# A change to a kernel

A Trainium2 kernel in raw Bass. Each change is traced through the code before it is run; then its result is given, and at the end why.

## The inputs

From the reference program:

~~~python
D_MODEL = 1024
BATCH = 1
SEQ = 512
DEPTH = 1
ATT_GROUPS = ((128, 1), (512, 4), (2048, 16))
ATT_HEADS_PER_GROUP = 4
ATT_HEADS = ATT_HEADS_PER_GROUP * len(ATT_GROUPS)
ATT_HEAD_DIM = 128
ATT_BLOCK = 128
ATT_W = ATT_HEADS * ATT_HEAD_DIM
ATT_OUT_W = ATT_HEADS_PER_GROUP * ATT_HEAD_DIM
RET_HEADS = 4
RET_QK_DIM = D_MODEL // RET_HEADS
RET_V_DIM = 2 * D_MODEL // RET_HEADS
RET_QK_W = RET_HEADS * RET_QK_DIM
RET_V_W = RET_HEADS * RET_V_DIM
RET_CHUNK = 128
D_FF = 4 * D_MODEL
IN_SPLITS = (ATT_W, ATT_W, ATT_W, RET_QK_W, RET_QK_W, RET_V_W, RET_V_W, D_MODEL, D_MODEL)
IN_W = sum(IN_SPLITS)
EPS = 1e-6
DEPTH_2 = 2
N_A_LAYERS = DEPTH_2 // 2
N_B_LAYERS = DEPTH_2 - N_A_LAYERS
EXPAND = 2
CONV_D = EXPAND * D_MODEL
CONV_WIDTH = 3
N_HEADS = 16
HEAD_DIM = D_MODEL // N_HEADS
N_KV_GROUPS = 4
HEADS_PER_GROUP = N_HEADS // N_KV_GROUPS
ATTN_D = N_HEADS * HEAD_DIM
KV_D = N_KV_GROUPS * HEAD_DIM
N_BRANCH = 3
N_KV_STREAMS = 6
ROT_DIM = HEAD_DIM // 4
N_LOCAL = 2
def setup_inputs(seed=0):
    out = dict(first_inputs(seed))
    for name, value in second_inputs(seed + 1).items():
        if name != "x":
            out[name + "_2"] = value
    return out
def setup_inputs(seed=0):
    import zlib
    import numpy as np
    out = dict(_drawn_inputs(seed))
    spreads = {}
    factors = {'norm1_g': 2.975,
     'q_norm_g': 8.0,
     'k_norm_g': 8.0,
     'ret_gn_g': 7.076,
     'ret_gn_b': 7.146,
     'norm2_g': 2.84,
     'a_norm_2': 21.392,
     'kv_norm_2': 64.0,
     'cmp_pos_k_2': 64.0,
     'cmp_w1_k_2': 27.696,
     'cmp_w2_k_2': 28.568,
     'cmp_pos_v_2': 124.109,
     'b_norm_2': 64.0,
     'final_norm_2': 162.093,
     'w_kv_2': 3.305,
     'cmp_w1_v_2': 8.0,
     'cmp_w2_v_2': 6.757,
     'b_w_in_2': 3.22,
     'b_w_out_2': 3.173}
    for name, (base, spread) in spreads.items():
        noise = np.random.default_rng([zlib.crc32(name.encode()), seed]).standard_normal(out[name].shape)
        drawn = base * np.exp(spread * noise) if base else spread * noise
        out[name] = jnp.asarray(drawn.astype(out[name].dtype))
    for name, factor in factors.items():
        out[name] = (out[name] * factor).astype(out[name].dtype)
    return out
~~~

## The kernel

This version passes the check below. Parts that the changes do not touch are left out, as marked.

~~~python
from contextlib import ExitStack
import numpy as np
import concourse.bass as bass
from concourse import mybir
F32 = mybir.dt.float32
F32R = mybir.dt.float32r
BF16 = mybir.dt.bfloat16
ALU = mybir.AluOpType
ACT = mybir.ActivationFunctionType
AX = mybir.AxisListType.X
S = 512
D = 1024
EPS = 1e-6
BIG = 1e30
NRAW = 3
# ... lines 16 to 19 left out
VECS = {}
_at = 0
for _name, _n in (("norm1_g", 8), ("norm2_g", 8), ("a_norm_2", 8), ("kv_norm_2", 8), ("b_norm_2", 8),
                  ("q_norm_g", 12), ("k_norm_g", 12), ("ret_gn_g", 16), ("ret_gn_b", 16), ("a_conv_w_2", 48),
                  ("cmp_pos_k_2", 32), ("cmp_pos_v_2", 32)):
# ... lines 25 to 27 left out
def constants():
# ... lines 29 to 66 left out
        cm.append(np.where(ok, 0, -BIG).astype(f))
        if qb == 0:
            keep = ok.astype(f)
# ... lines 70 to 98 stand in the diff
    names = [(*key, half) for half in range(2)]
    for half in range(2):
        chunk(names[half], matrix, r0 + half * 512, 4, c0, 512, kind)
    for b in range(4):
        TILES[(*key, b)] = (form, tuple(names), b, 512, 8, xs, freed)
def lay_out():
    for g in range(3):
        for part, off in (("q", 0), ("k", 1536), ("v", 3072)):
# ... lines 107 to 109 left out
        for part, off in (("rq", 4608), ("rk", 5632)):
# ... lines 111 to 139 left out
    for c in range(2):
        chunk(("pa", c), "w_proj_a", 0, 4, c * 512, 512)
        for j in range(4):
            col(("pa", c, j), ("pa", c), j * 128, 4, ("oa",), "out_d")
    for c in range(4):
        chunk(("wo", c), "w_out", 0, 8, c * 256, 256)
# ... lines 146 to 155 stand in the diff
    for c in range(8):
        for n, part in ((1, "c"), (2, "u"), (0, "b"), (3, "z")):
            chunk((part, c), "a_w_in_2", 0, 8, n * 2048 + c * 256, 256)
            for j in range(2):
                col((part, c, j), (part, c), j * 128, 8, ("x", 2), "out_d")
    for c in range(8):
        chunk(("ao", c), "a_w_out_2", 0, 16, c * 128, 128)
        col(("ao", c, 0), ("ao", c), 0, 16, ("cy",), "out_d")
    for part, n in (("ck", 0), ("cv", 1), ("ks", 2), ("kw", 4)):
# ... lines 165 to 168 left out
    for part in "kv":
# ... lines 170 to 173 left out
    for p in range(2):
        for c in range(2):
            chunk(("nq", p, c), "b_w_in_2", p, 8, c, 256, "heads")
            for ii in range(2):
                col(("nq", p, c * 2 + ii), ("nq", p, c), ii * 128, 8, ("x", 4), "out_a")
    for c in range(4):
        chunk(("nz", c), "b_w_in_2", 0, 8, 1072 + c * 256, 256)
        for j in range(2):
            col(("nz", c * 2 + j), ("nz", c), j * 128, 8, ("x", 4), "out_a")
    for c in range(2):
# ... lines 184 to 195 stand in the diff
    for x in range(_wide):
        _held[_next + x] = _c
    _next = (_next + _wide) % 4
# ... lines 199 to 228 stand in the diff
    out = []
    for new in AFTER.get(name, []):
        if new[0] == "seven":
            out.append(("part", *new[1:]))
        elif new in PIECES:
            out += [("w_piece", new, x) for x in range(4)]
        elif name not in LATE and new not in PIECED:
            out.append(("w", NTH[new]))
    return out
# ... lines 238 to 249 left out
    for half in range(2):
# ... lines 251 to 258 left out
def whole(*keys):
# ... lines 260 to 270 left out
    at = ROOT[s]
# ... lines 272 to 277 left out
def skewed(items):
    active, out = [], []
    items = list(items)
    while items or active:
# ... lines 282 to 289 left out
        for a in active:
            parts.append(a.pop(0))
            if a:
                left.append(a)
        active = started + left
        out.append(parts)
# ... lines 296 to 319 stand in the diff
def make_order():
    o = [("warm", i) for i in range(WARM[0])]
# ... lines 322 to 333 left out
        for part in "qk":
# ... lines 335 to 338 left out
        at = len(main)
# ... lines 340 to 397 left out
    main += flat([steps(("nz", f)) for f in range(4)])
# ... lines 399 to 408 left out
    fill = [steps(("nz", f)) for f in range(4, 8)] + [steps_of("bo", 0, b, half) for b in range(3) for half in range(2)]
# ... lines 410 to 538 left out
    key = (name, c, b)
# ... lines 540 to 548 left out
for _p in range(2):
    for _qb in range(4):
        for _ip in range(0, 4, 4 if _qb == 0 else 2):
            for _n in range(2):
                _cnt = (4, 2, 1, 1)[_qb]
                _g = LAST_GROUP[_p, _qb] = (_p, _qb, _n, _ip)
                GROUPS[_g] = []
                FIRST_GROUP.setdefault((_p, _qb), _g)
                for _i in range(_ip, _ip + (4 if _qb == 0 else 2), _cnt):
                    GROUPS[_g].append(len(UNITS))
                    UNITS.append((_p, _qb, _n, _i, _cnt))
# ... lines 560 to 566 stand in the diff
        0: [('warm', 6), ('warm', 24), ('warm', 4), ('warm', 16), ('warm', 23), ('warm', 14), ('warm', 20), ('warm', 11), ('warm', 25), ('warm', 8), ('warm', 1), ('warm', 10), ('warm', 19), ('warm', 7), ('warm', 17), ('turn_x', 0, 0), ('warm', 3), ('warm', 2), ('warm', 21), ('warm', 15), ('warm', 9), ('warm', 26), ('warm', 0), ('warm', 12), ('turn_x', 1, 0), ('turn_x', 0, 1), ('warm', 27), ('warm', 13), ('warm', 5), ('warm', 18), ('warm', 22), ('turn_x', 1, 1)],
        5: [('turn_x', 2, 0)], 6: [('turn_x', 2, 1)], 16: [('turn_x', 2, 3)], 17: [('turn_x', 2, 2)],
        42: [('turn_qk', 'q', 0, 2)], 53: [('turn_qk', 'q', 0, 0)], 61: [('turn_qk', 'q', 0, 3)],
# ... lines 570 to 942 left out
        self.sems, self.at, self.count, self.newest = {}, {}, {}, None
# ... lines 944 to 947 left out
    def tell(self, name, *key, by=1):
        self.count[name] = self.count.get(name, 0) + by
        self.at[name, *key] = self.count[name]
        self.newest = name, self.count[name]
        return self.sem(name), by
    def told(self, name, *key):
        return self.sem(name), self.at[name, *key] if self.counted else 1
# ... lines 955 to 957 left out
        name, value = self.at["end", phase, engine] if self.counted else (next(iter(self.sems)), 1)
# ... lines 959 to 963 left out
    def wait_ge(self, sem, value):
        if self.passed.get(id(sem), 0) < value:
            self.passed[id(sem)] = value
            if self.e is not None:
                self.e.wait_ge(sem, value)
class Counted:
    def then_inc(self, sem, by):
        return self
# ... lines 972 to 976 left out
class Ring:
    def __init__(self, numbers, held):
        self.numbers, self.held, self.n, self.got = numbers, held, 0, {}
    def take(self, key, leaves):
        b = self.numbers[self.n % len(self.numbers)]
        self.n += 1
        self.got[key] = b
        before = self.held.get(b)
        self.held[b] = leaves
        return b, before
# ... lines 987 to 989 left out
def program(nc, ctx, a, out):
    S_ = Signals(nc, ctx)
    tell, told, ended = S_.tell, S_.told, S_.ended
# ... lines 993 to 1006 left out
    xl = sb("xl", [128, 8, S], F32R)
# ... lines 1008 to 1022 left out
    def v_(name, j=None):
        lo, hi = VECS[name]
# ... lines 1025 to 1031 left out
    with ExitStack() as top:
# ... lines 1033 to 1040 left out
        with ExitStack() as mid:
# ... lines 1042 to 1047 left out
            with ExitStack() as ph:
# ... lines 1049 to 1053 left out
                st = sb("st", [128, 4, 48], F32, ph)
# ... lines 1055 to 1068 left out
    with ExitStack() as ph:
        hh = sb("hh", [128, 16, S], F32R, ph)
        hl = sb("hl", [128, 16, S], F32R, ph)
# ... lines 1072 to 1125 left out
    gained = [tmp[2], tmp[3], tmp45[:, 0, :], tmp45[:, 1, :]]
    idb, cab = cb[:, 0:128], cb[:, 128:256]
    Ab = nqu[0][:, :, :].rearrange("p (a b) (c d) -> p a b c d", a=2, c=2)
# ... lines 1129 to 1134 stand in the diff
        if at < 4:
            where = 2 * k + at // 2, slice(at % 2 * 256, at % 2 * 256 + 256)
            return [t[:, where[0], where[1]] for t in (xh, xl)]
        return [t[:, k, (at - 4) * 256:(at - 3) * 256] for t in (xeh, xel)]
    def raw_half(name):
        at = SLOT[PLACE[name]]
        return raw[at // 2][:, at % 2 * 1024:at % 2 * 1024 + 1024]
    def split_half(name):
        at = WSLOT[name]
        return [t[at // 2][:, at % 2 * 1024:at % 2 * 1024 + 1024] for t in (wh, wl)]
    def shot_place(g, piece):
        return {"11": tmp[2 + g % 2], "21": tmp[g % 2], "22": tmp[4], "12": tmp[5]}[piece]
    def piece_before(f, g, piece):
        back = f * 4 + g - (2 if piece in ("11", "21") else 1)
        return (*divmod(back, 4), piece) if back >= 0 else None
    def two(ap):
        return ap.rearrange("p (t q) -> p t q", t=2)
# ... lines 1152 to 1154 left out
    def rs_half(piece):
        T = int(piece[1]) - 1
        return rs[:, T * 256:(T + 1) * 256].unsqueeze(1).broadcast_to([128, 2, 256])
    def h_pieces(f, k):
        return [("hl", f, k // 4, f"{k % 4 // 2 + 1}{T}") for T in (1, 2)]
    held = {}
    rings = {}
    def new_rings():
        held.clear()
# ... lines 1164 to 1171 stand in the diff
    last = {("bo", 1, b) for b in range(4)}
    def ring_of(key):
        return "main_n" if key in late else "main_k" if key in kv_late else "bo" if key in last else "main"
    def bank_of(ring, key):
        return banks[rings[ring].got[key]]
    def tile_bank(key):
        return bank_of(ring_of(key), key)
# ... lines 1179 to 1213 left out
    def xo(b, c=None):
        return oT[:, slice(0, 8) if c is None else slice(4 * c, 4 * c + 4), b * 128:(b + 1) * 128]
# ... lines 1216 to 1219 left out
        return list(GROUPS)[GROUP_AT[G] - 3] if GROUP_AT[G] >= 3 else None
    def x_event(s, k):
        return (("xT", 0, k), ("out_d", ("wo", k // 2, k % 2)), ("out_d", ("down", 1, k, 0)), ("out_d", ("ao", k, 0)))[s]
# ... lines 1223 to 1231 stand in the diff
        r, hi, lo = r[:, 0:m], hi[:, 0:m], lo[:, 0:m]
        if CHUNKS[n][6] == "heads":
            return [(r.rearrange("p (k f i c) -> p i k f c", k=8, f=2, i=2)[:, i],
                     *(t.rearrange("p (k i f c) -> p i k f c", k=8, f=2, i=2)[:, i] for t in (hi, lo)))
                    for i in range(2)]
        return [(r, hi, lo)]
    LAST_UNIT = {(x[0], x[1]): u for u, x in enumerate(UNITS)}
    LAST_P0 = max(u for u, x in enumerate(UNITS) if x[0] == 0)
    CMP = [(p, qb) for p in range(2) for qb in range(4)]
    def follow(engine, *parts):
        named = {f.__name__.rstrip("_"): f for f in parts}
        for what, *k in own_order(engine, named):
            named[what](*k)
# ... lines 1245 to 1251 left out
    def tensor(e):
# ... lines 1253 to 1275 left out
        def sum_squares(s):
            bank = take("ssq", ("ssq", s), ("root", s))
            w.wait_ge(*told("square", 0, "ones"))
            w.wait_ge(*told("sum_square", s, "lo"))
            e.matmul(bank[:, :], ones_r[:, :], rsl1[:, 0, :], start=True, stop=False)
            e.matmul(bank[:, :], ones_r[:, :], rsl1[:, 1, :], start=False, stop=True).then_inc(*tell("ssq", s))
        def mm(key, k):
            form, names, at, C, K, xs, freed = TILES[key]
# ... lines 1284 to 1289 left out
            elif name in PIECED:
                w.wait_ge(*told("lo", name, kk * CHUNKS[PLACE[name]][5] // 512))
            elif kk == 0 or name == SPLIT[0]:
                w.wait_ge(*told("lo", name))
# ... lines 1294 to 1296 left out
            if xs == ("x", 0):
                for b in range(4) if form == "col" else (at,):
                    w.wait_ge(*told("xl", 0, *x_part(b, k)))
# ... lines 1300 to 1305 left out
            W = CHUNKS[PLACE[name]][5]
            hi, lo = (t[j][:, kk * W:(kk + 1) * W] for t in (wh, wl))
            if form in ("row", "turned"):
# ... lines 1309 to 1311 left out
                else:
                    w.wait_ge(*told("xh", "turned", k))
                    w.wait_ge(*told("xl", "turned", k))
                    h, l = (t[:, at * 128:(at + 1) * 128] for t in (xht[:, k, :], turned_low(k)))
                trio = (h, hi), (h, lo), (l, hi)
            else:
                o = bank[0:C, :]
                hi, lo = hi[:, at:at + C], lo[:, at:at + C]
                trio = (hi, h), (hi, l), (lo, h)
            for n, (p, q) in enumerate(trio):
# ... lines 1322 to 1324 left out
            elif kk == kn - 1 and LAST[name] == key:
                m.then_inc(*tell("half", name))
        def seven(f, g, n):
# ... lines 1328 to 1337 stand in the diff
            for t in range(2):
                for k in range(4):
                    w.wait_ge(*(told("xl", 1, k + 4, "sums") if X_PART[n] > 3 else told("xl", 1, k + 4 * (X_PART[n] > 1))))
                    c = slice(k * 256 + t * 128, k * 256 + t * 128 + 128)
                    h, l = x_sum(n, k)
                    for x, (p, q) in enumerate(((hi, h), (hi, l), (lo, h))):
# ... lines 1344 to 1346 left out
            m.then_inc(*tell("tile", ("seven", f, g, n)))
# ... lines 1348 to 1509 left out
        def cmp_values(p, qb):
# ... lines 1511 to 1513 left out
            if (p, qb) != CMP[0]:
                w.wait_ge(*told("gathered_a", *CMP[CMP.index((p, qb)) - 1]))
# ... lines 1516 to 1518 left out
        def scores_n(u):
# ... lines 1520 to 1522 left out
            two = [take("scores_n", ("scores_n", u, f), ("exp_n", u, f)) for f in range(2)]
# ... lines 1524 to 1533 left out
        def masks_n(u):
            p, qb, n, i0, cnt = UNITS[u]
            N = (qb + 1) * 128
            for j in range(cnt):
                for f in range(2):
                    bank = bank_of("scores_n", ("scores_n", u, f))
                    m = e.matmul(bank[:, (j + 1) * N - 128:(j + 1) * N], idb, cab, start=False, stop=j == cnt - 1)
                    if j == cnt - 1:
                        m.then_inc(*tell("scores_n", u, f))
# ... lines 1543 to 1564 left out
        def end(phase):
            S_.close(phase, "pe")
# ... lines 1567 to 1569 left out
    def scalar(e):
# ... lines 1571 to 1576 left out
        def after(phase, *engines):
            for x in engines or ("pe", "act", "dve"):
                w.wait_ge(*ended(phase, x))
        e.dma_start(vec[:, 0:8], a["vecs"][:, 0:8]).then_inc(*tell("dec", "gain", by=16))
        w.wait_ge(*told("eps"))
        act(rs[:, 0:1], eps[:, 0:1], ACT.Sqrt)
        def w_(j):
            name = CHUNK_AT[j]
            n = PLACE[name]
            w.wait_ge(*told(f"raw{SLOT[n]}", n))
            for old in BEFORE.get(name, ()):
                w.wait_ge(*told(*chunk_read(old)))
            for r, hi, _ in split_views(name, raw[SLOT[n]], wh[WSLOT[name]], wl[WSLOT[name]]):
                m = e.copy(hi, r)
            m.then_inc(*tell("hi", name))
        def w_piece(name, x):
            n = PLACE[name]
            w.wait_ge(*told(f"raw{SLOT[n]}", n))
            for old in BEFORE.get(name, ()):
                w.wait_ge(*told(*chunk_read(old)))
# ... lines 1597 to 1610 stand in the diff
            if piece_before(f, g, piece):
# ... lines 1612 to 1622 stand in the diff
            w.wait_ge(*(told("st_out", f, g, c) if c == "12" else told("st_out", f, g, c, "relu")))
            act(t[:, :], t[:, :], ACT.Square).then_inc(*tell("up_sq", f, g, c))
            if f:
                w.wait_ge(*told("tile", ("down", 0, 7, 0)))
            else:
                after("mix")
            w.wait_ge(*told("up_sq", f, g, c))
            e.copy(h_part(hh, g, c), two(t[:, :])).then_inc(*tell("hh", f, g, c))
# ... lines 1631 to 1634 left out
        def x_norm(b):
# ... lines 1636 to 1640 left out
            act(xr[:, b, 1:2], xr[:, b, 0:1], ACT.Sqrt, bias=eps[:, 0:1], scale=1.0 / D).then_inc(*tell("sd", "x", b))
        def x_in(b, j):
# ... lines 1643 to 1653 left out
            if (b, j) == (2, 3):
                e.dma_start(dist[:, :], a["c_dist"]).then_inc(*tell("dist", by=16))
# ... lines 1656 to 1659 left out
        def x_again():
            after("ret")
            for b in range(4):
                e.dma_start(xa[:, b, :], a["x"][0, b * 128:(b + 1) * 128, :]).then_inc(*tell("dist", "x_again", b, by=16))
        def x_raw(k):
            w.wait_ge(*told("x_raw", k))
            w.wait_ge(*told("tile", ("v", 2, 3)))
            e.copy(xT[:, k, :], bank_of("aux", ("x_raw", k))[:, :]).then_inc(*tell("xT", 0, k))
        def sum_split(s):
            w.wait_ge(*told("sum_square", s, 7))
            w.wait_ge(*told("xl", s, 5))
            e.copy(rsl1[:, 0, :], tmp[5][:, :]).then_inc(*tell("square", s, "hi"))
        def square(s, k):
# ... lines 1673 to 1676 left out
            if k >= 3:
                w.wait_ge(*told("sum_square", s, k - 2))
# ... lines 1679 to 1681 left out
            elif s == 2:
                w.wait_ge(*told("sum_square", 1, 7))
                for c in ("11", "12", "21", "22"):
                    w.wait_ge(*told("hl", 1, 3, c))
                w.wait_ge(*told("hl", 1, 2, "21"))
# ... lines 1687 to 1689 left out
        def root(s):
            w.wait_ge(*told("ssq", s))
            if s == 2:
                w.wait_ge(*told("st_out", 1, 3, "21", "relu"))
            elif s == 3:
                w.wait_ge(*told("out_d", ("z", 7, 1)))
            act(rs[:, :], bank_of("ssq", ("ssq", s))[:, :], ACT.Sqrt, bias=eps[:, 0:1], scale=1.0 / D).then_inc(
# ... lines 1697 to 1748 left out
        def normed(H):
# ... lines 1750 to 1856 left out
        def down(f, k, _):
# ... lines 1858 to 1864 left out
        def z_gate(c, j):
# ... lines 1866 to 1986 left out
        def nz(f):
# ... lines 1988 to 2025 left out
        def end(phase):
            S_.close(phase, "act")
            if phase == "att":
                after("att")
                e.dma_start(dec[:, :], dec_v[:, 0, :]).then_inc(*tell("dec", 0, by=16))
# ... lines 2031 to 2035 left out
    def vector(e):
        w = Queue(e)
        def stt(o, x, s, y, op0, op1):
            return e.scalar_tensor_tensor(out=o, in0=x, scalar=s, in1=y, op0=op0, op1=op1)
# ... lines 2040 to 2079 left out
            e.tensor_copy(blocks(turned_low(k), 4), order(xl[:, k, :], 4)).then_inc(*tell("xl", "turned", k))
        def sum_split(s):
            w.wait_ge(*told("square", s, "hi"))
            e.tensor_tensor(rsl1[:, 1, :], tmp[5][:, :], rsl1[:, 0, :], ALU.subtract).then_inc(*tell("sum_square", s, "lo"))
# ... lines 2084 to 2090 left out
                e.tensor_tensor(tmp[5][:, :], tmp[5][:, :], tmp[k % 2][:, :], ALU.add).then_inc(*tell("sum_square", s, k))
# ... lines 2092 to 2184 left out
        def normed(H):
# ... lines 2186 to 2191 left out
        def mix_zero():
# ... lines 2193 to 2211 left out
        def mix_sum():
# ... lines 2213 to 2223 left out
        def mix_parts(g):
# ... lines 2225 to 2235 left out
        def mix_add(h):
# ... lines 2237 to 2241 left out
        def ret_qk(part, h, j):
            key = (part, h, j)
            hi, lo = ret_slot(part, j)
# ... lines 2245 to 2247 left out
        def rv(h, b):
            key = ("rv", h, b)
            hi, lo = ret_values(h)
# ... lines 2251 to 2267 left out
        def decay_parts(h, kb):
            w.wait_ge(*told("out_a", "decay", h, kb))
            decayed, low = ret_low(kb)
# ... lines 2271 to 2278 left out
        def ret_norm(h, qb):
# ... lines 2280 to 2283 left out
            e.tensor_scalar(ret_out(h)[:, qb, :], bank[:, :], b[:, 6:7], b[:, 9:10], ALU.subtract, ALU.mult).then_inc(
                *tell("oN", h, qb))
        def gated_ret(h, jj):
# ... lines 2287 to 2290 left out
            e.tensor_scalar(t2, bank_of("aux", ("gated_ret", h, jj))[:, :], v_("ret_gn_g", f), v_("ret_gn_b", f),
                            ALU.mult, ALU.add).then_inc(*tell("ret_gain", h, jj))
        def gated_mul(h, jj):
# ... lines 2294 to 2297 left out
        def gated_low(h, jj):
            w.wait_ge(*told("orh", h, jj))
            e.tensor_tensor(orl[:, jj, :], gated[:, jj, :], orh[:, jj, :], ALU.subtract).then_inc(*tell("orl", h, jj))
        def pb(h, c, j):
            if h:
# ... lines 2303 to 2305 left out
                e.tensor_tensor(yb[:, f, :], yb[:, f, :], tile_bank(key)[:, :], ALU.add).then_inc(*tell("out_d", key))
        def split_oa(h):
            w.wait_ge(*told("oah", h))
            e.tensor_tensor(oal[:, h, :], oa[:, h, :], oah[:, h, :], ALU.subtract).then_inc(*tell("oal", h))
# ... lines 2310 to 2314 left out
        def pa(c, j):
# ... lines 2316 to 2322 left out
            e.tensor_tensor(sg[:, :], sg[:, :], yb[:, f, :], ALU.add).then_inc(*tell("y", f))
        def pa_low(c, j):
            f = c * 4 + j
            w.wait_ge(*told("yh", f))
            e.tensor_tensor(yl[:, f, :], qk[f][:, :], yh[:, f, :], ALU.subtract).then_inc(*tell("yl", f))
        def add_x(key, k, s, gname):
# ... lines 2329 to 2333 left out
            elif key[1]:
                w.wait_ge(*told("out_d", ("down", 0, k, 0)))
            else:
                w.wait_ge(*told("square", 1, k))
            e.tensor_tensor(xT[:, k, :], xT[:, k, :], tile_bank(key)[:, :], ALU.add).then_inc(*tell("out_d", key))
# ... lines 2339 to 2342 left out
            if k >= 3:
                w.wait_ge(*told("xl", s, k - 3))
# ... lines 2345 to 2349 left out
        def low(s, k):
            if s == 1:
                t, v = tmp[2 + k % 3], between[:, k % 2, :]
                w.wait_ge(*told("xh", 1, k))
                if k < 4:
                    e.tensor_tensor(xl[:, 2 * k, 0:256], t[:, 0:256], xh[:, 2 * k, 0:256], ALU.subtract)
                    w.wait_ge(*told("xh", 1, k, "sums"))
                    e.tensor_tensor(xl[:, 2 * k, 256:512], v[:, 0:256], xh[:, 2 * k, 256:512], ALU.subtract).then_inc(
                        *tell("xl", 1, k))
                else:
                    e.tensor_tensor(xl[:, 2 * k - 7, :], t[:, :], xh[:, 2 * k - 7, :], ALU.subtract).then_inc(*tell("xl", 1, k))
                    w.wait_ge(*told("xh", 1, k, "sums"))
                    e.tensor_tensor(xel[:, k - 4, :], v[:, 0:768], xeh[:, k - 4, :], ALU.subtract).then_inc(*tell("xl", 1, k, "sums"))
                return
            w.wait_ge(*told("xh", s, k))
            e.tensor_tensor(xl[:, k, :], tmp[2 + k % 3][:, :], xh[:, k, :], ALU.subtract).then_inc(*tell("xl", s, k))
        def wo(c, j):
# ... lines 2367 to 2370 left out
            if k >= 2:
                w.wait_ge(*(told("xl", 1, k - 2, "sums") if k >= 6 else told("xl", 1, k - 2)))
            if k < 4:
                e.tensor_tensor(v[:, 0:256], t[:, 0:256], t[:, 256:512], ALU.subtract).then_inc(*tell("x_sum", k))
# ... lines 2375 to 2377 left out
            stt(v[:, 0:256], xT[:, k - 4, 256:512], v_("norm2_g", k - 4), t[:, 256:512], ALU.mult, ALU.subtract).then_inc(
# ... lines 2379 to 2381 left out
            stt(v[:, 256:512], xT[:, k - 4, 0:256], minus_g[:, k - 4:k - 3], v[:, 0:256], ALU.mult, ALU.add).then_inc(
                *tell("x_sum", k, "x_least"))
            w.wait_ge(*told("x_sum", k, "x_least"))
            e.tensor_tensor(v[:, 512:768], t[:, 0:256], v[:, 256:512], ALU.add).then_inc(*tell("x_sum", k))
        def down(f, k, _):
            add_x(("down", f, k, 0), k, 2, "a_norm_2" if f else None)
        def ao(k, _):
            add_x(("ao", k, 0), k, 3, "kv_norm_2")
        def part(f, g, n):
# ... lines 2391 to 2413 stand in the diff
                *tell("hl", f, g, c))
        def c_(c, j):
# ... lines 2416 to 2422 left out
        def u(c, j):
# ... lines 2424 to 2429 left out
            w.wait_ge(*(told("cyl", f - 4) if f >= 4 else told("xl", 2, 7)))
            e.tensor_scalar(t[:, :], p[:, 2:], v_("a_conv_w_2", 32 + f), None, ALU.mult).then_inc(*tell("conv", f, 0))
            w.wait_ge(*told("conv", f, 0))
            stt(t[:, :], p[:, 1:S + 1], v_("a_conv_w_2", 16 + f), t[:, :], ALU.mult, ALU.add).then_inc(*tell("conv", f, 1))
            w.wait_ge(*told("conv", f, 1))
            stt(t[:, :], p[:, 0:S], v_("a_conv_w_2", f), t[:, :], ALU.mult, ALU.add).then_inc(*tell("conv", f, 2))
# ... lines 2436 to 2443 left out
        def z(c, j):
# ... lines 2445 to 2447 left out
            w.wait_ge(*(told("cy", f - 2) if f >= 2 else told("ssq", 2)))
            e.tensor_tensor(t2[:, :], tile_bank(key)[:, :], rs[:, :], ALU.mult).then_inc(*tell("out_d", key))
        def z_gate(c, j):
# ... lines 2451 to 2455 left out
        def z_low(c, j):
            f = c * 2 + j
            w.wait_ge(*told("cyh", f))
            e.tensor_tensor(cyl[:, f, :], tmp[2 + f % 4][:, :], cyh[:, f, :], ALU.subtract).then_inc(*tell("cyl", f))
# ... lines 2460 to 2470 left out
        def place(part, p):
# ... lines 2472 to 2491 left out
        def key_in(n, p):
# ... lines 2493 to 2495 left out
            w.wait_ge(*(told("rope", "k", 0, p) if n else told("xl", 3, 7)))
            stt(t[:, :], tile_bank(key)[:, :], NSA_SCALE, rs[:, :], ALU.mult, ALU.mult).then_inc(*tell("out_d", key))
# ... lines 2498 to 2504 left out
        def rope_k(n, p):
# ... lines 2506 to 2515 left out
            e.tensor_tensor(ksf[:, n, p, :], ksf[:, n, p, :], t[:, :], ALU.add).then_inc(*tell("rope_done", "k", n, p))
# ... lines 2517 to 2559 left out
        def cmp_scores(p, qb):
# ... lines 2561 to 2575 left out
            e.tensor_tensor(sv, sv, wt[:, 0:8].unsqueeze(2).broadcast_to([128, 8, 32]), ALU.subtract).then_inc(
                *tell("cmp_mask", "sub", p, qb))
        def cmp_norm(p, qb):
# ... lines 2579 to 2586 left out
            e.tensor_reduce(wt[:, 8:16], sv, AX, ALU.add).then_inc(*tell("cmp_den", p, qb, 0))
# ... lines 2588 to 2599 left out
        def cmp_turn(p, qb):
            w.wait_ge(*told("pc_hi", p, qb))
            e.tensor_tensor(pcs[p][64:128, qb, :], bank_of("cmp_n", ("cmp_turn", p, qb))[0:64, :], pcs[p][0:64, qb, :],
                            ALU.subtract).then_inc(*tell("pc_lo", p, qb))
        def split_k(p):
            w.wait_ge(*told("split_hi", "k", p))
            e.tensor_tensor(ksT[:, :, p, :], ksf[:, :, p, :], k_hi(p), ALU.subtract).then_inc(*tell("split_lo", "k", p))
        def split_q(p, qb):
            c = slice(qb * 128, qb * 128 + 128)
            w.wait_ge(*told("split_hi", "q", p, qb))
            e.tensor_tensor(nqr[p][:, :, c], nqf[p][:, :, c], q_hi(p, qb), ALU.subtract).then_inc(*tell("split_lo", "q", p, qb))
        def exps_n(u, f):
# ... lines 2612 to 2615 left out
            w.wait_ge(*told("scores_n", u, f))
# ... lines 2617 to 2620 left out
            e.tensor_reduce(wt[:, c:c + cnt], bank_of("scores_n", ("scores_n", u, f))[:, 0:cnt * N].rearrange(
                "p (s k) -> p s k", s=cnt), AX, ALU.max, negate=True).then_inc(*tell("nmx_n", u, f))
# ... lines 2623 to 2661 left out
        def split_o(p, qb):
            c = slice(qb * 128, qb * 128 + 128)
            w.wait_ge(*told("zh", p, qb))
            e.tensor_tensor(xl[:, 4 * p:4 * p + 4, c], oT[:, 4 * p:4 * p + 4, c], xh[:, 4 * p:4 * p + 4, c],
                            ALU.subtract).then_inc(*tell("zl", p, qb))
        def bo(c, b):
# ... lines 2668 to 2671 left out
            e.tensor_tensor(o, o, tile_bank(key)[:, :].rearrange("p (j q) -> p j q", j=4), ALU.add).then_inc(
                *tell("out_d", key))
        def bo_gain(b):
            w.wait_ge(*told("ss", ("bo", 0, b)))
            w.wait_ge(*told("fg"))
            e.tensor_scalar(ss[:, b, 4:5], ss[:, b, 0:1], 1.0 / D, EPS, ALU.mult, ALU.add)
# ... lines 2678 to 2681 left out
        def bo_end(b):
            w.wait_ge(*told("rc", "fin", b))
            w.wait_ge(*told("fg"))
# ... lines 2685 to 2691 stand in the diff
               split_o, bo, bo_gain, bo_rc, bo_end, end)
    def pool(e):
        w = Queue(e)
        def rate(u):
# ... lines 2696 to 2699 left out
            for f in range(2):
                c, t = f * 8 + n * 4 + i0, probs_n[(2 * u + f) % 8]
                w.wait_ge(*told("exp_n", u, f))
                for j in range(cnt):
                    x = t[:, j * N:(j + 1) * N]
# ... lines 2705 to 2724 stand in the diff
            e.dma_start(xn[:, b, :], a["x"][0, b * 128:(b + 1) * 128, :]).then_inc(*tell(f"x{b}", by=16))
        load_x(0)
        e.dma_start(ident, a["c_base"][:, 0:128]).then_inc(*tell("base", by=16))
        load_x(1)
        for n, (name, matrix, r0, K, c0, C, kind) in enumerate(CHUNKS):
# ... lines 2730 to 2736 stand in the diff
                                rows_of(m, r0 + k * 128, K, c0, C)).then_inc(*tell("rest" if x else "first", by=16))
                for b in (2, 3):
# ... lines 2739 to 2747 stand in the diff
                                rows_of(m, r0, 4, c0 + f * 512, 256)).then_inc(*tell(f"raw{slot}", n, by=16))
            elif kind == "heads":
                for f in range(2):
                    e.dma_start(raw[slot][:, :].rearrange("p (k f c) -> p k f c", k=8, f=2)[:, :, f, :],
                                rows_of(m, 0, 8, r0 * 512 + f * 256 + c0 * 128, 128)).then_inc(
                        *tell(f"raw{slot}", n, by=16))
            else:
                e.dma_start(raw[slot][:, 0:K * C].rearrange("p (k c) -> p k c", k=K), rows_of(m, r0, K, c0, C)).then_inc(
                    *tell(f"raw{slot}", n, by=16))
        for b in range(4):
# ... lines 2758 to 2760 left out
            e.dma_start(xo(b), x_mid[b].rearrange("p (j q) -> p j q", j=8)).then_inc(*tell(f"x{b}", "back", by=16))
        for b in range(4):
            for c in range(2) if b < 3 else (1,):
                w.wait_ge(*(told("ssum", "fin", b) if c else told("out_a", "fin", b)))
                e.dma_start(out_of(b, c), rows_fin(b, c)).then_inc(*tell("out", b, c, by=16))
# ... lines 2766 to 2825 left out
~~~

## The check

Each version is built for the chip and then run in the instruction-level simulator with its race detector on. The run must end, and the outputs must be finite and agree with the reference within bounds. A version can fail by a data race, a semaphore race, a deadlock, NaN or inf, wrong values, a read of memory that it has not written, or a refusal by the build. The simulator fills memory that was never written with NaN and refuses most reads of bytes that still belong to an earlier tile.

## Change 1, to the kernel above

~~~diff
--- before.py
+++ after.py
@@ -70,29 +70,24 @@
     nsa = np.concatenate([cos, sin, causal] + cm + [keep], 1).astype(f)
     return {"c_base": base, "c_dist": dist, "c_dec": dec, "c_nsa": nsa}
 CHUNKS = []
-SPLIT = []
 TILES = {}
 ORDER = []
-SEVENS = [(0, 1), (1, 1), (0, 2), (0, 7), (0, 6), (1, 2), (0, 5), (1, 7), (0, 3), (0, 4),
-          (1, 6), (2, 1), (1, 5), (2, 2), (2, 7), (1, 3), (1, 4),
-          (2, 6), (3, 1), (2, 5), (3, 2), (3, 7), (3, 6), (2, 3), (3, 5), (2, 4), (3, 3), (3, 4)]
-SUM_OF = {1: ("A", 0), 7: ("A", 1), 6: ("A", 2), 3: ("A", 3), 5: ("B", 1), 2: ("C", 0), 4: ("D", 0)}
-PRODUCT_OF = {x: n for n, x in SUM_OF.items()}
-ADDED = {("A", 1): "B", ("A", 2): "D", ("A", 3): "C", ("B", 1): "D"}
+SEVENS = [(0, 1), (1, 1), (2, 1), (0, 2), (1, 2), (0, 7), (1, 7), (0, 6), (1, 6), (0, 5), (1, 5), (0, 3), (0, 4),
+          (1, 3), (1, 4), (3, 1), (2, 2), (3, 2), (2, 7), (3, 7), (2, 6), (3, 6), (2, 5), (3, 5), (2, 3), (2, 4),
+          (3, 3), (3, 4)]
+SUM_OF = {7: 0, 5: 1, 6: 2, 3: 3}
+MADE_OF = (((0, 0), (1, 0)), ((1, 0), (1, 1)), (1, (0, 0)), ((0, 1), 2))
+SUM_STEPS = [(q, n, step) for p in range(0, 8, 2)
+             for each in (((0, 0), (1, 0)), ((0, 1), (1, 1)), ((3, 0), (2, 0)), ((2, 1),), ((3, 1),))
+             for n, step in each for q in (p, p + 1)]
 INTO = {1: "12", 6: "12", 5: "12", 3: "12", 2: "11", 7: "21", 4: "21"}
 SHOT = {1: "11", 6: "21", 5: "22"}
 X_PART = {1: 0, 5: 1, 2: 2, 3: 3, 7: 4, 6: 5, 4: 6}
 PIECE_OF = {2: "11", 5: "22", 3: "12", 4: "21"}
-def quarter_use(g, x):
-    at = SEVENS.index
-    return at((g, 5)) - 3 if x == "B" else at((g, {"A": 1, "C": 2, "D": 4}[x]))
-QUARTER_LOADS = sorted(((x, g) for g in range(4) for x in "ABCD"), key=lambda y: quarter_use(y[1], y[0]))
 def rows_of(w, r0, K, c0, C):
     return w[r0:r0 + K * 128, c0:c0 + C].rearrange("(k p) c -> p k c", p=128)
 def chunk(name, matrix, r0, K, c0, C, kind="split"):
     CHUNKS.append((name, matrix, r0, K, c0, C, kind))
-    if kind not in ("whole", "quarter"):
-        SPLIT.append(name)
 def col(key, name, c0, K, xs, freed):
     TILES[key] = ("col", (name,), c0, 128, K, xs, freed)
 def rows(key, matrix, r0, c0, xs, freed, form="row", kind="split"):
@@ -146,10 +141,11 @@
         for j in range(2):
             col(("wo", c, j), ("wo", c), j * 128, 8, ("y",), "out_d")
     for f in range(2):
-        for x, g in QUARTER_LOADS:
-            chunk(("quarter", f, g, x), "w_up", 512 * (x in "CD"), 4, f * 2048 + g * 512 + 256 * (x in "BD"), 256,
-                  "quarter")
-        SPLIT.extend(("seven", f, g, n) for g, n in SEVENS)
+        for g, n in SEVENS:
+            if n in SUM_OF:
+                chunk(("seven", f, g, n), SUM_OF[n], f * 4 + g, 4, 0, 256, "sum")
+            else:
+                chunk(("seven", f, g, n), "w_up", 512 * (n != 1), 4, f * 2048 + g * 512 + 256 * (n == 4), 256, "quarter")
         for c in range(8):
             chunk(("down", f, c), "w_down", f * 2048, 16, c * 128, 128)
             col(("down", f, c, 0), ("down", f, c), 0, 16, ("h", f), "out_d")
@@ -184,12 +180,12 @@
         rows(("bo", c), "b_w_out_2", 0, c * 512, ("z",), "ss")
 lay_out()
 PLACE = {c[0]: n for n, c in enumerate(CHUNKS)}
-PLACE_IN_SPLIT = {name: n for n, name in enumerate(SPLIT)}
+SPLIT = [c[0] for c in CHUNKS if c[6] != "whole"]
 CHUNK_AT = [x for x in SPLIT if x[0] != "seven"]
 NTH = {name: j for j, name in enumerate(CHUNK_AT)}
 WSLOT, BEFORE, AFTER = {}, {}, {}
 _next, _held = 0, [None] * 4
-for _n, _c in enumerate(SPLIT):
+for _c in SPLIT:
     _wide = 1 if _c[0] == "seven" else 2
     WSLOT[_c] = _next // 2 if _wide == 2 else _next
     _old = {_held[_next + x] for x in range(_wide)} - {None}
@@ -199,30 +195,20 @@
     if _old:
         BEFORE[_c] = sorted(_old, key=SPLIT.index)
         AFTER.setdefault(BEFORE[_c][-1], []).append(_c)
-def last_use(name):
-    if name[0] == "quarter":
-        return PLACE_IN_SPLIT["seven", name[1], name[2], {"A": 3, "B": 5, "C": 2, "D": 4}[name[3]]]
-    return PLACE_IN_SPLIT.get(name, -1)
 SLOT, RAW_BEFORE = [], []
-_held = [None] * 6
-for _n, _c in enumerate(CHUNKS):
-    _busy = [-1 if x is None else last_use(x) for x in _held]
-    if _c[6] == "quarter":
-        SLOT.append(min(range(6), key=lambda x: _busy[x]))
-        _halves = [SLOT[-1]]
-    else:
-        if _c[0][0] == "down":
-            SLOT.append(min(range(3), key=lambda x: max(_busy[2 * x:2 * x + 2])))
-        else:
-            SLOT.append((SLOT[-1] + 1) % (2 if _c[0][0] in ("nz", "bo") else NRAW) if SLOT else 0)
-        _halves = [2 * SLOT[-1], 2 * SLOT[-1] + 1]
+_held, _next = [None] * 6, 0
+for _c in CHUNKS:
+    _next %= 4 if _c[0][0] in ("nz", "bo") else 6
+    _halves = [_next] if _c[0][0] == "seven" else [_next, _next + 1]
+    SLOT.append(_halves[0] if _c[0][0] == "seven" else _next // 2)
     RAW_BEFORE.append(sorted({_held[x] for x in _halves} - {None}, key=lambda x: PLACE[x]))
     for x in _halves:
         _held[x] = _c[0]
+    _next = _halves[-1] + 1
 LAST = {name: key for key, spec in TILES.items() for name in spec[1]}
 def chunk_read(name):
     if name[0] == "seven":
-        return ("tile", name)
+        return "tile", name
     key = LAST[name]
     return ("tile", key) if TILES[key][1][-1] == name else ("half", name)
 def after_chunk(name):
@@ -296,24 +282,20 @@
     return out
 def ret_qk_steps(h):
     return flat([steps((part, h, j)) for part in ("rq", "rk") for j in range(2)])
-def sum_ready(g, x, step):
-    at = SEVENS.index
-    return at((g, 5)) - 7 if x == "B" else at((g, PRODUCT_OF[x, step - 1])) - 3
 def sevens(f):
-    line = SEVENS
-    sums = sorted((sum_ready(g, x, step), g, x, step) for g in range(4) for x, step in ADDED)
     out, low = [], []
-    for i, (g, n) in enumerate(line):
-        while sums and (sums[0][0] <= i or i == len(line) - 1):
-            out.append(("sum_weights", f, *sums.pop(0)[1:]))
+    for i, (g, n) in enumerate(SEVENS):
         out.append(("seven", f, g, n))
         if f == 0 and i == ROOT[1]:
             out += [("sum_squares", 1), ("root", 1)]
-        if n in SHOT:
-            out.append(("shot", f, g, n))
+        if n in (2, 6, 5):
+            out.append(("shot", f, g, 1 if n == 2 else n))
+        if n in PIECE_OF:
+            out.append(("piece_sum", f, g, PIECE_OF[n]))
+        out += after_chunk(("seven", f, g, n))
         if n in PIECE_OF:
             out.append(("piece", f, g, PIECE_OF[n]))
-        out += after_chunk(("seven", f, g, n)) + low
+        out += low
         low = [("piece_low", f, g, PIECE_OF[n])] if n in PIECE_OF else []
     return out + low
 WARM = (18, 23, 28)
@@ -560,7 +542,6 @@
 GROUP_OF = {u: g for g, us in GROUPS.items() for u in us}
 GROUP_AT = {g: n for n, g in enumerate(GROUPS)}
 ORDER += flat([[t] + after_tile(*t) for t in make_order()])
-SUMS = [t[1:] for t in ORDER if t[0] == "sum_weights"]
 STRETCHES = {}
 STRETCHES['', 'att'] = {
     "tensor": {
@@ -1129,6 +1110,7 @@
     Fb = [t[:, :, :].rearrange("p (a b) (c d) -> p a b c d", a=2, c=2) for t in (nqu[1], nqf[1])]
     XS = {"x": (xh, xl, "xl"), "or": (orh, orl, "orl"), "oa": (oah, oal, "oal"), "y": (yh, yl, "yl"),
           "h": (hh, hl, "hl"), "cy": (cyh, cyl, "cyl"), "z": (xh, xl, "zl")}
+    sums = nc.dram_tensor("sums", (8, 4, 128, 1024), F32, kind="Internal").ap()
     minus_g = between[:, 0, 1020:1024]
     def x_sum(n, k):
         at = X_PART[n]
@@ -1164,8 +1146,8 @@
         rings.update(main=Ring((0, 1, 2, 3, 4), held), aux=Ring((5, 6, 7), held), ssq=Ring((7,), held),
                      x_in=Ring((4, 5, 6, 7), held), cmp_k=Ring((6, 7), held), cmp_v=Ring((4, 5), held),
                      aux_k=Ring((3, 4), held), main_k=Ring((0, 1, 2), held), cmp_n=Ring((5, 6, 7), held),
-                     scores_n=Ring((0, 1, 2, 6), held), turn_n=Ring((3, 4), held), st12=Ring((0, 1), held), st11=Ring((2, 3), held),
-                     st21=Ring((4, 5), held), acc=Ring((5,), held),
+                     scores_n=Ring((0, 1, 2, 6), held), turn_n=Ring((3, 4), held), st12=Ring((0, 1, 2), held), st11=Ring((3, 4), held),
+                     st21=Ring((5, 6), held), acc=Ring((5,), held),
                      main_n=Ring((7,), held), bo=Ring((0, 1, 2, 3), held))
     kv_late = {("gate",)} | {("nz", f) for f in range(4)} | {("nq", p, i) for p in range(2) for i in range(4)}
     late = {("nz", f) for f in range(4, 8)} | {("bo", 0, b) for b in range(4)}
@@ -1223,9 +1205,11 @@
     def x_part(b, k):
         return (b, k // 4) if b < 2 else (2, k // 2)
     def raw_free(old):
-        if old[0] == "quarter":
-            return ("lo", ("seven", old[1], old[2], {"A": 3, "B": 5, "C": 2, "D": 4}[old[3]]))
         return ("w1", *old[1:]) if old[0] == "w1" else ("lo", old, 3) if old in PIECED else ("lo", old)
+    def sum_of(q, n, step):
+        return f"sum{SUM_STEPS.index((q, n, step)) % 4}"
+    def sum_block(n, q):
+        return sums[q, n].rearrange("p (k c) -> p k c", k=4)
     def split_views(name, r, hi, lo):
         n = PLACE[name]
         m = CHUNKS[n][3] * CHUNKS[n][5]
@@ -1328,10 +1312,8 @@
             into = INTO[n]
             if n in (1, 2, 7):
                 take("st" + into, ("st", f, g, into), ("st_out", f, g, into))
-            elif n == 4:
-                w.wait_ge(*told("st_out", f, g, "22"))
             else:
-                w.wait_ge(*told("shot", f, g, {6: 1, 5: 6, 3: 5}[n]))
+                w.wait_ge(*(told("st_out", f, g, "22") if n == 4 else told("shot", f, g, {6: 1, 5: 6, 3: 5}[n])))
             bank = bank_of("st" + into, ("st", f, g, into))
             w.wait_ge(*told("lo", ("seven", f, g, n)))
             hi, lo = split_half(("seven", f, g, n))
@@ -1597,14 +1579,11 @@
             c = slice(x * 512, x * 512 + 512)
             e.copy(wh[WSLOT[name]][:, c], raw[SLOT[n]][:, c]).then_inc(*tell("hi", name, x))
         def part(f, g, n):
-            name, (x, step) = ("seven", f, g, n), SUM_OF[n]
-            if step:
-                w.wait_ge(*told(f"sum{SUMS.index((f, g, x, step)) % 3}", f, g, x, step))
-            else:
-                w.wait_ge(*told(f"half{SLOT[PLACE['quarter', f, g, x]]}", f, g, x))
+            name = "seven", f, g, n
+            w.wait_ge(*told(f"half{SLOT[PLACE[name]]}", name))
             for old in BEFORE[name]:
                 w.wait_ge(*told(*chunk_read(old)))
-            e.copy(split_half(name)[0], raw_half(("quarter", f, g, x))).then_inc(*tell("hi", name))
+            e.copy(split_half(name)[0], raw_half(name)).then_inc(*tell("hi", name))
         def shot(f, g, n):
             piece = SHOT[n]
             w.wait_ge(*told("tile", ("seven", f, g, n)))
@@ -1612,11 +1591,8 @@
                 w.wait_ge(*told("hl", *piece_before(f, g, piece)))
             elif piece == "11":
                 w.wait_ge(*told("xl", 1, 6 + g, "sums"))
-                w.wait_ge(*told("xl", 1, 6 + g))
-            elif piece == "21":
-                w.wait_ge(*told("sum_square", 1, 7))
             else:
-                w.wait_ge(*told("ssq", 1))
+                w.wait_ge(*(told("sum_square", 1, 7) if piece == "21" else told("ssq", 1)))
             e.copy(shot_place(g, piece)[:, :], bank_of("st12", ("st", f, g, "12"))[:, :]).then_inc(*tell("shot", f, g, n))
         def piece(f, g, c):
             t = shot_place(g, c)
@@ -2391,23 +2367,26 @@
             name = "seven", f, g, n
             w.wait_ge(*told("hi", name))
             hi, lo = split_half(name)
-            e.tensor_tensor(lo, raw_half(("quarter", f, g, SUM_OF[n][0])), hi, ALU.subtract).then_inc(*tell("lo", name))
-        def piece(f, g, c):
+            e.tensor_tensor(lo, raw_half(name), hi, ALU.subtract).then_inc(*tell("lo", name))
+        def piece_sum(f, g, c):
             t = shot_place(g, c)
+            n, into = {"12": (3, "12"), "11": (2, "11"), "22": (5, "21"), "21": (4, "21")}[c]
+            bank = bank_of("st" + into, ("st", f, g, into))[:, :]
+            w.wait_ge(*told("tile", ("seven", f, g, n)))
+            if c != "12":
+                w.wait_ge(*told("shot", f, g, {"11": 1, "22": 5, "21": 6}[c]))
+                e.tensor_tensor(t[:, :], bank, t[:, :], ALU.add if c == "11" else ALU.subtract).then_inc(
+                    *tell("st_out", f, g, c))
+            elif piece_before(f, g, c):
+                w.wait_ge(*told("hl", *piece_before(f, g, c)))
+            else:
+                w.wait_ge(*told("ssq", 1))
             w.wait_ge(*told("rs", 1))
             if c == "12":
-                w.wait_ge(*told("tile", ("seven", f, g, 3)))
-                w.wait_ge(*(told("hl", *piece_before(f, g, c)) if f or g else told("ssq", 1)))
-                stt(two(t[:, :]), two(bank_of("st12", ("st", f, g, "12"))[:, :]), 0.0, rs_half(c), ALU.max,
-                    ALU.mult).then_inc(*tell("st_out", f, g, c))
-                return
-            n, into, op = {"11": (2, "11", ALU.add), "22": (7, "21", ALU.subtract), "21": (4, "21", ALU.subtract)}[c]
-            w.wait_ge(*told("tile", ("seven", f, g, n)))
-            w.wait_ge(*told("shot", f, g, {"11": 1, "22": 5, "21": 6}[c]))
-            e.tensor_tensor(t[:, :], bank_of("st" + into, ("st", f, g, into))[:, :], t[:, :], op).then_inc(
-                *tell("st_out", f, g, c))
-            w.wait_ge(*told("st_out", f, g, c))
-            stt(two(t[:, :]), two(t[:, :]), 0.0, rs_half(c), ALU.max, ALU.mult).then_inc(*tell("st_out", f, g, c, "relu"))
+                stt(two(t[:, :]), two(bank), 0.0, rs_half(c), ALU.max, ALU.mult).then_inc(*tell("st_out", f, g, c))
+            else:
+                w.wait_ge(*told("st_out", f, g, c))
+                stt(two(t[:, :]), two(t[:, :]), 0.0, rs_half(c), ALU.max, ALU.mult).then_inc(*tell("st_out", f, g, c, "relu"))
         def piece_low(f, g, c):
             w.wait_ge(*told("hh", f, g, c))
             e.tensor_tensor(h_part(hl, g, c), two(shot_place(g, c)[:, :]), h_part(hh, g, c), ALU.subtract).then_inc(
@@ -2685,7 +2664,7 @@
             stt(fin(b, 1), xo(b, 1), ss[:, b, 6:7], final_gains[1], ALU.mult, ALU.mult).then_inc(*tell("ssum", "fin", b))
         def end(phase):
             S_.close(phase, "dve")
-        follow("vector", normed, mix_zero, mix_sum, mix_parts, mix_add, ret_norm, gated_mul, gated_low, pa_low, low, part, piece, piece_low, z_gate, z_low, place, cmp_norm, exps_n,
+        follow("vector", normed, mix_zero, mix_sum, mix_parts, mix_add, ret_norm, gated_mul, gated_low, pa_low, low, part, piece_sum, piece_low, z_gate, z_low, place, cmp_norm, exps_n,
                x_gain, x_low, x_turn, w_part, w_piece, x_norm, sum_split, square, w_, root, norm, q, k_, norm_qk, turn_qk, scores, mix_log, mix_pick, mix, rq, rk, rv, decay, decay_parts, ret, gated_ret, pb, split_oa,
                gb, pa, wo, down, ao, c_, u, b_, z, nsa_consts, ck, cv, turn_rs, ks, kw, rope_k, hidden, compressed_k,
                compressed_v, gates, nq_, rope_q, cmp_scores, cmp_turn, split_k, split_q, rate, turn_n, gather, gate_o,
@@ -2705,20 +2684,25 @@
                     m = e.tensor_scalar(x, x, wt[:, 32 + c + j:33 + c + j],
                                         gts[:, qb, (p * 2 + f) * 4 + i0 + j, 1 + n:2 + n], ALU.mult, ALU.mult)
                 m.then_inc(*tell("rated", u, f))
-        def sum_weights(f, g, x, step):
-            name, more = ("quarter", f, g, x), CHUNKS[PLACE["quarter", f, g, ADDED[x, step]]]
-            n = SUMS.index((f, g, x, step))
-            if n >= 3:
-                w.wait_ge(*told(f"sum{n % 3}", *SUMS[n - 3]))
-            if (x, step - 1) in PRODUCT_OF:
-                w.wait_ge(*told("lo", ("seven", f, g, PRODUCT_OF[x, step - 1])))
+        def added(x, q):
+            return sum_block(x, q) if isinstance(x, int) else rows_of(a["w_up"], x[1] * 512, 4, q * 512 + x[0] * 256, 256)
+        def sum_weights(q, n, step):
+            j, other = SUM_STEPS.index((q, n, step)), MADE_OF[n][step]
+            if j >= 4:
+                w.wait_ge(*told(f"sum{j % 4}", *SUM_STEPS[j - 4]))
+            if step:
+                w.wait_ge(*told(sum_of(q, n, 0), q, n, 0))
+            if isinstance(other, int):
+                w.wait_ge(*told(sum_of(q, other, 1), q, other, 1))
+            if step:
+                e.dma_start(sum_block(n, q), added(other, q), accum_op=ALU.add, max_dma_last_dim=4096).then_inc(
+                    *tell(sum_of(q, n, step), q, n, step, by=16))
             else:
-                w.wait_ge(*told(f"half{SLOT[PLACE[name]]}", f, g, x))
-            e.dma_start(raw_half(name).rearrange("p (k c) -> p k c", k=4), rows_of(a[more[1]], *more[2:6]),
-                        accum_op=ALU.add).then_inc(*tell(f"sum{n % 3}", f, g, x, step, by=16))
-        def end(phase):
-            return
-        follow("pool", sum_weights, rate, end)
+                e.dma_start(sum_block(n, q), added(other, q)).then_inc(*tell(sum_of(q, n, step), q, n, step, by=16))
+        w.wait_ge(*told("tile", ("q", 0, 3)))
+        for each in SUM_STEPS:
+            sum_weights(*each)
+        follow("pool", rate)
     def sync(e):
         w = Queue(e)
         def load_x(b):
@@ -2730,7 +2714,7 @@
             slot = SLOT[n]
             for old in RAW_BEFORE[n]:
                 w.wait_ge(*told(*raw_free(old)))
-            m = a[matrix]
+            m = None if kind == "sum" else a[matrix]
             if n == 0:
                 for x, (k, K) in enumerate(((0, 1), (1, 3))):
                     e.dma_start(raw[0][:, k * 512:(k + K) * 512].rearrange("p (k c) -> p k c", k=K),
@@ -2739,9 +2723,12 @@
                     load_x(b)
                 e.dma_start(vec[:, 8:], a["vecs"][:, 8:]).then_inc(*tell("vec", by=16))
                 e.dma_start(ones[:, :], a["c_base"][:, 128:256]).then_inc(*tell("vec", "ones", by=16))
+            elif kind == "sum":
+                w.wait_ge(*told(sum_of(r0, matrix, 1), r0, matrix, 1))
+                e.dma_start(raw_half(name), sums[r0, matrix]).then_inc(*tell(f"half{slot}", name, by=16))
             elif kind == "quarter":
                 e.dma_start(raw_half(name).rearrange("p (k c) -> p k c", k=K), rows_of(m, r0, K, c0, C)).then_inc(
-                    *tell(f"half{slot}", *name[1:], by=16))
+                    *tell(f"half{slot}", name, by=16))
             elif kind == "pair":
                 for f in range(2):
                     e.dma_start(raw[slot][:, :].rearrange("p (k f c) -> p k f c", k=4, f=2)[:, :, f, :],
~~~

### Trace

1. The hunks, in the diff's order.
 - Constants: `SEVENS` gets a new order; `SUM_OF` now numbers four sums; `MADE_OF` and `SUM_STEPS` are added; the quarter-load tables and `SPLIT`'s manual fill go.
 - `lay_out`: one chunk per product, of kind "sum" or "quarter".
 - `SPLIT` is derived from `CHUNKS`; `SLOT` and `RAW_BEFORE` become a plain ring of six raw halves.
 - `sevens`: shot 1 moves behind product 2; `piece_sum` is a new item; `sum_weights` leaves `ORDER`, and `SUMS` goes.
 - `program`: a DRAM tensor `sums` (8, 4, 128, 1024); rings st12 (0,1,2), st11 (3,4), st21 (5,6).
 - `raw_free` loses its quarter case; `sum_of` and `sum_block` are new.
 - PE `seven`: the same waits, folded. ScalarE `part` and `shot`: one wait per half, and one `xl` wait dropped.
 - VectorE: `part` reads its own half; `piece` becomes `piece_sum`.
 - Pool: 64 DMAs build the sums in DRAM. Sync: loads them into raw halves.

2. Sum algebra. With A=(0,0), B=(1,0), C=(0,1), D=(1,1) as (column half, row half), `MADE_OF` gives sum 0 = A+B, sum 1 = B+D, sum 2 = sum 1 + A, sum 3 = C + sum 2. The old code used A+B for product 7, B+D for 5, A+B+D for 6 and all four for 3. `SUM_OF = {7: 0, 5: 1, 6: 2, 3: 3}` agrees. Columns `q * 512 + x[0] * 256` with q = 4f+g equal the old `f * 2048 + g * 512 + 256 * (...)`. Values hold.

3. Pool semaphores. For p=0 the steps number 0..15: j=0 is (0,0,0), j=4 is (0,0,1), j=10 is (0,2,0), j=12 is (0,2,1), j=14 is (0,3,1); the last is j=63. Can two DMAs share one semaphore in flight? `if j >= 4: w.wait_ge(*told(f"sum{j % 4}", *SUM_STEPS[j - 4]))` leaves one per semaphore. The Trainium skill, on DMA, says that an accumulate reads its destination and writes later with nothing holding the bytes, so the earlier DMA's full count must be awaited: j=4 waits for j=0, j=12 for j=10 through `told(sum_of(q, n, 0), q, n, 0)`, and j=14 for j=12 through `told(sum_of(q, other, 1), q, other, 1)`. j=10 reads sum 1 and waits for j=6. Sync waits `told(sum_of(r0, matrix, 1), r0, matrix, 1)` before its load. No gap among these.

4. Operands. Both DMA sides are [128, 4, 256]; the sync load moves [128, 1024] into a 1024-wide half. Accumulation is issued from Pool, the software-generated kind that the skill requires for it. How the builder treats `max_dma_last_dim=4096` is not printed. `follow("pool", rate)` drops the no-op `end`; whether `own_order` needs it is in lines left out, so nothing rests on it.

5. PSUM banks. At f=0 st12 hands out 0, 1, 2 to g=0,1,2, and g=3 takes bank 0 again at (3,1), index 15; its release `st_out(0,0,"12")` comes from `piece_sum` at (0,3), index 11. st11: g=2 takes bank 3 at index 16, after the index 3 release. st21: g=2 takes bank 5 at index 18, after (0,4) at index 12. ssq keeps bank 7 to itself now. Takes are safe provided the releases run.

6. Dropped wait in `shot` "11". `told("xl", 1, 6 + g)` and the "sums" one count on the same semaphore, and VectorE issues the "sums" increment second; its value is one higher and cannot be reached without the first. Closed.

7. Queue order of the new `sevens`, since ScalarE and VectorE now meet pairs of groups back to back. Indices: 0 (0,1), 3 (0,2), 4 (1,2), 5 (0,7), 6 (1,7), 7 (0,6), 8 (1,6), 9 (0,5), 10 (1,5), 11 (0,3), 12 (0,4), 13 (1,3). At index 3 the items are seven, shot(0,1), piece_sum(0,"11"), part, piece(0,"11"), with low set to piece_low(0,"11"); at index 4 shot(1,1), piece_sum(1,"11"), part, piece(1,"11"), then piece_low(0,"11"). "11" lives in `tmp[2 + g % 2]`, and `piece_before` steps back 2, so g=0 and g=1 wait for nothing of each other.

8. The same for "22". `"22": tmp[4]` is one buffer, and `piece_before` steps back 1 for it. For shot (0,1,5): back = 0·4+1−1 = 0, giving (0,0,"22"). ScalarE therefore runs `w.wait_ge(*told("hl", *piece_before(f, g, piece)))` on hl(0,0,"22") before the copy. Who increments it? VectorE's `piece_low(0,0,"22")`, with `*tell("hl", f, g, c)`. Where does that sit?
 - Index 9: seven(0,5), shot(0,5), piece_sum(0,"22"), parts, piece(0,"22"); low becomes piece_low(0,"22").
 - Index 10: seven(1,5), shot(1,5), piece_sum(1,"22"), parts, piece(1,"22"), and only then `out += low`, which is piece_low(0,"22").

9. VectorE at index 10 thus reaches piece_sum(0,1,"22") first. With c = "22" it runs `w.wait_ge(*told("shot", f, g, {"11": 1, "22": 5, "21": 6}[c]))`, a wait for shot(0,1,5). That shot sits on ScalarE behind hl(0,0,"22"), whose increment is behind this wait on VectorE. Can an earlier `hl` increment meet the value? Before it come only piece_low(0,"11") and piece_low(1,"11"); the counted value includes the missing one. The skill describes the ScalarE and VectorE queues as strict FIFO, so neither wait can be passed.

10. Could the order differ from the list? `own_order` and most of `STRETCHES` are left out; the printed stretch is `'', 'att'`, an earlier phase. The diff renames the vector item `piece` to `piece_sum` without touching any stretch entry, which points to none naming these items. The old `SEVENS` had (0,5) at 6 and (1,5) at 12, with piece_low(0,"22") emitted at index 7, so its pattern never closed this loop.

11. Remaining places. Indices 22 and 23, (2,5) and (3,5), repeat the loop. "12" escapes: piece_sum(1,"12") at 13 waits for hl(0,"12"), and piece_low(0,"12") is emitted at index 12. "21" uses `tmp[g % 2]` with a step back of 2, and its shots at 7 and 8 carry no such wait.

12. Weighing. The sums in DRAM, their semaphores and the banks trace clean. The cycle shot(0,1,5) → piece_low(0,0,"22") → piece_sum(0,1,"22") → shot(0,1,5) is fixed by program order and holds on every schedule that follows `ORDER`. PE then stops at (1,3), which needs shot(1,5). The forecast is a deadlock in the first half of the up projection.

Verdict before the run: it deadlocks (chance of passing: 8 in 100).

### Result

The version deadlocked.

~~~text
DeadlockException: Deadlock detected!
simulate(): machine quiescent with 13 timeline(s) still parked — deadlock:
  Core 0: ACT waits for DVE, DVE waits for ACT.
  Core 0: ACT is stuck at I-11869 (TensorCopy, kernel.py:1596): hl (Sem145) is 2 and must be >= 3. DVE I-14326 (TensorTensor, kernel.py:2392) would add 1, but comes 3 instructions after I-14320, where DVE is stuck; 29 more instructions would add to it.
  Core 0: DVE is stuck at I-14320 (TensorTensor, kernel.py:2378): shot (Sem143) is 5 and must be >= 6. ACT I-11869 (TensorCopy, kernel.py:1596) would add 1, but ACT is stuck at it; 18 more instructions would add to it.
  Core 0: PE is stuck at I-4495 (EventSemaphore, just before kernel.py:1326): shot (Sem143) is
~~~

## Trying a fix

Steps 8 and 9 found it: ACT waits for hl 3, DVE for shot 6, the copy where ACT stands; PE's line is cut. Step 11 names the repeat at (3,5). The repair must put `piece_low` of "22" before the next `piece_sum`; `sevens` does so for both pairs.

~~~diff
--- before.py
+++ after.py
@@ -291,4 +291,5 @@
         if n in (2, 6, 5):
             out.append(("shot", f, g, 1 if n == 2 else n))
+        out += low
         if n in PIECE_OF:
             out.append(("piece_sum", f, g, PIECE_OF[n]))
@@ -296,5 +297,4 @@
         if n in PIECE_OF:
             out.append(("piece", f, g, PIECE_OF[n]))
-        out += low
         low = [("piece_low", f, g, PIECE_OF[n])] if n in PIECE_OF else []
     return out + low
~~~

VectorE now runs `piece_low` (0,0,"22") before `piece_sum` (0,1,"22"). It needs only `hh` from `piece` at index 9, ahead of the waiting shot on ScalarE, so the loop opens; index 23 opens likewise. The increments of `hl` keep their order, and the "12" waits still find their producer earlier. The main risk is a second fault in later phases, where the new raw slots meet left-out lines, or in the accumulating DMAs. Chance of passing: 77 in 100.

The patched version passed the check.

The run confirms that `out += low` behind the shot and ahead of `piece_sum` opens the loop; it says nothing of a chip, where the patched version was not run. The patch cures the fault and keeps the change. It moves every `piece_low` but the last of each `f` ahead of the next index's `piece_sum` and parts, more places than the two "22" pairs need, so VectorE gives up running those parts first. Both values of `f` are covered.

## Why change 1 failed

The rule: a buffer shared by all groups, here `tmp[4]`, needs its last reader of one group to stand, in that reader's own queue, before any item of the next group that waits, directly or through the other engine, for that reader. An item in another engine's queue, such as shot(0,1,5), may wait for the reader, as long as what the reader needs from that engine stands ahead of it. The strict FIFO queues of step 9 are the chip's own, so the failing version would hang a chip too (not run). Before the change (0,5) stood at 6 and (1,5) at 12, with piece_low(0,0,"22") at 7.

The trace in hindsight. The forecast of a deadlock was right, and by the true cause: steps 8 and 9 decided it and hold. Step 5's remark that ssq keeps bank 7 to itself holds against the three st rings but not against every ring, since `aux`, `x_in`, `cmp_k`, `cmp_n` and `main_n` also name bank 7; nor is it new, since the old st rings named only banks 0 to 5. Step 11's remark that the "21" shots at 7 and 8 carry no such wait is complete for f = 0 only: at f = 1 they wait for hl(0,2,"21") and hl(0,3,"21"), whose `piece_low` items are emitted in the first half, so no loop closes there. Step 10 rested partly on left-out `own_order` and stretch lines; the result settles that the engines' order does keep the cycle. The patched version, which keeps both lines, passes with the accumulating DMA and its `max_dma_last_dim=4096`, left open in step 4, and without Pool's `end`. The repeat at 22 and 23 was not reached by the failing run; the patched version places `piece_low` ahead of `piece_sum` there too, and it ran to the end.

To carry over. When a reordering puts two groups' items back to back over a single shared buffer, list each engine's items in emitted order and check that, in the queue of the engine that makes the release of the first group's use, no item that waits for that release, directly or through another FIFO engine, stands ahead of it. Check also that what the release needs from another engine stands there ahead of the item that waits for the release.
